# A change to a kernel

A Trainium2 kernel in Tile. Each change is traced through the code before it is run; then its result is given, and at the end why.

## The inputs

From the reference program:

~~~python
D_MODEL = 1024
BATCH = 1
SEQ = 1024
DEPTH = 2
DEC_BATCH = 8
DEC_SEQ = 8
PAST_LEN = 8192
PAGE_SIZE = 128
GM_WIDTH = 1024
GM_GROUPS = 8
GM_GROUP_CH = GM_WIDTH // GM_GROUPS
CHUNK = 128
HEAD_DIM = 64
HEADS_PER_GROUP = 8
DIL_CONFIGS = ((128, 1), (512, 4), (2048, 16))
N_DIL = 3
ATT_QKV_WIDTH = N_DIL * HEADS_PER_GROUP * HEAD_DIM
ATT_OUT_WIDTH = HEADS_PER_GROUP * HEAD_DIM
BAND = 128
ROPE_THETA = 10000.0
RMS_EPS = 1e-6
LN_EPS = 1e-5
NEG = -1e30
kernel_name = 'dilated_gmlp_hybrid_step'
_drawn_inputs = setup_inputs
def setup_inputs(seed: int = 0) -> dict:
    key = jax.random.key(seed)
    ks = jax.random.split(key, 24)
    f32 = jnp.float32
    def nrm(k, shape, scale):
        return scale * jax.random.normal(k, shape, f32)
    in_width = sum(_proj_sizes())
    cshape = lambda win: (DEPTH, DEC_BATCH, min(win, PAST_LEN), 2, HEADS_PER_GROUP, HEAD_DIM)
    return {
        'x_prompt': nrm(ks[0], (BATCH, SEQ, D_MODEL), 1.0),
        'x_sample': nrm(ks[1], (DEC_BATCH, DEC_SEQ, D_MODEL), 1.0),
        'cache_kv_w128': nrm(ks[2], cshape(128), 1.0),
        'cache_kv_w512': nrm(ks[3], cshape(512), 1.0),
        'cache_kv_w2048': nrm(ks[4], cshape(2048), 1.0),
        'c_prompt': nrm(ks[5], (BATCH, D_MODEL), 1.0),
        'c_sample': nrm(ks[6], (DEC_BATCH, D_MODEL), 1.0),
        'w_ada': nrm(ks[7], (DEPTH, D_MODEL, 3 * D_MODEL), 0.5 * D_MODEL ** -0.5),
        'b_ada': nrm(ks[8], (DEPTH, 3 * D_MODEL), 0.01),
        'norm_g': 1.0 + nrm(ks[9], (DEPTH, D_MODEL), 0.05),
        'w_in': nrm(ks[10], (DEPTH, D_MODEL, in_width), D_MODEL ** -0.5),
        'gm_ln_g': 1.0 + nrm(ks[11], (DEPTH, GM_WIDTH), 0.05),
        'gm_ln_b': nrm(ks[12], (DEPTH, GM_WIDTH), 0.02),
        'gm_ws': nrm(ks[13], (DEPTH, GM_GROUPS, CHUNK, CHUNK), CHUNK ** -0.5),
        'gm_bs': 1.0 + nrm(ks[14], (DEPTH, GM_GROUPS, CHUNK), 0.1),
        'w_gm_out': nrm(ks[15], (DEPTH, GM_WIDTH, D_MODEL), GM_WIDTH ** -0.5),
        'w_att_out': nrm(ks[16], (DEPTH, ATT_OUT_WIDTH, D_MODEL), ATT_OUT_WIDTH ** -0.5),
        'w_o': nrm(ks[17], (DEPTH, D_MODEL, D_MODEL), D_MODEL ** -0.5),
        'final_g': 1.0 + nrm(ks[18], (D_MODEL,), 0.05),
    }
def setup_inputs(seed=0):
    import zlib
    import numpy as np
    out = dict(_drawn_inputs(seed))
    spreads = {}
    factors = {'cache_kv_w128': 6.912,
     'cache_kv_w512': 6.9,
     'cache_kv_w2048': 7.074,
     'b_ada': 3.82,
     'gm_ln_b': 2.91,
     'gm_bs': 4.803}
    for name, (base, spread) in spreads.items():
        noise = np.random.default_rng([zlib.crc32(name.encode()), seed]).standard_normal(out[name].shape)
        drawn = base * np.exp(spread * noise) if base else spread * noise
        out[name] = __import__('jax').numpy.asarray(drawn.astype(out[name].dtype))
    for name, factor in factors.items():
        out[name] = (out[name] * factor).astype(out[name].dtype)
    return out
~~~

## The kernel

This version passes the check below. Parts that the changes do not touch are left out, as marked.

~~~python
from collections import deque
from contextlib import ExitStack
import numpy as np
import concourse.bass as bass
import concourse.tile as tile
from concourse import mybir
from concourse._compat import with_exitstack
import concourse._compat as _compat
def _quiet(msg, *args, **kwargs):
    pass
_compat.warn_once_per_call_stack = _quiet
_compat.log.warn_once_per_call_stack = _quiet
try:
    bass.log.warn_once_per_call_stack = _quiet
except Exception:
    pass
FT = mybir.dt.float32
FR = mybir.dt.float32r
AF = mybir.ActivationFunctionType
OP = mybir.AluOpType
AX = mybir.AxisListType
D = 1024
SEQ = 1024
NB = 8
NT = 8
SMP = NB * NT
T = SEQ + SMP
L = 2
PAST = 8192
RMS_EPS = 1e-6
LN_EPS = 1e-5
NEG = -1e30
P0 = (0, 384, 768)
PW = (384, 384, 320)
NP = 3
NSLOT = 21
SLOT = 1152
NH = 8
WARM = 0
XS = 6
RATE = (3.2, 2.8)
SHUF = [(x + 16) % 32 for x in range(32)]
C0 = {"u": 0, "v": 1024, "za": 2048, "q": 3072, "k": 4608, "val": 6144, "zb": 7680, "ga": 8192, "gb": 9216}
CONST = {}
def _col_time():
    c = np.arange(SEQ)
    return 16 * (c % 64) + c // 64
def _group_time(g):
    if g == 2:
        return _col_time()
    x = np.arange(SEQ)
    if g == 1:
        blk, q = x // 128, x % 128
        r4, b, m, i = blk // 2, blk % 2, q // 32, q % 32
        return 16 * (32 * b + i) + r4 + 4 * m
    b, q = x // 128, x % 128
    return 128 * b + 16 * (q % 8) + q // 8
def _head_dim_order():
    p = np.arange(64)
    a, w = p // 32, p % 32
    return (w // 16) * 32 + a * 16 + w % 16
def _chunk_order():
    q = np.arange(128)
    return 16 * (q % 8) + q // 8
def _constants():
    half = 32
    inv = (10000.0 ** (-np.arange(half, dtype=np.float64) / half)).astype(np.float32)
    pos = np.concatenate([_col_time(), np.tile(PAST + np.arange(NT), NB)]).astype(np.float32)
    ang = (inv[:, None] * pos[None, :]).astype(np.float64)
    d = np.tile(_head_dim_order(), 2)
    cos = np.cos(ang)[d % 32].astype(np.float32)
    sin = (np.sin(ang)[d % 32] * np.where(d < 32, -1.0, 1.0)[:, None]).astype(np.float32)
    rope = np.concatenate([cos, sin], axis=1)
    def mask(ok):
        return np.where(ok, 0.0, NEG).astype(np.float32)
    parts = {}
# ... lines 77 to 114 left out
    at, off = {}, 0
    for k, v in parts.items():
        at[k] = (off, v.shape[1])
        off += v.shape[1]
    return rope, np.concatenate(list(parts.values()), axis=1), at
ROPE, PACK, PACK_AT = _constants()
NPACK = PACK.shape[1]
# ... lines 122 to 137 left out
JOBS = _job_list()
def _job_columns(job):
    kind = job[0]
    if kind in ("val", "q", "k"):
        _, g, pr = job
        base = C0[kind] + g * 512 + pr * 128
        if kind == "val":
            return base + np.arange(128)
        d = _head_dim_order()
        return base + np.concatenate([d, 64 + d])
    return C0[kind] + job[1] * 128 + np.arange(128)
class Builder:
    def __init__(self, ctx, tc, a):
# ... lines 151 to 153 left out
        pool = lambda name, bufs, **k: ctx.enter_context(tc.tile_pool(name=name, bufs=bufs, **k))
# ... lines 155 to 159 left out
        self.psum = pool("psum", 1, space=bass.MemoryType.PSUM)
# ... lines 161 to 168 left out
    def nm(self, s):
        self.nname += 1
        return f"{s}{self.nname}"
    def slot(self, shape, dt=FT, name="s"):
        return self.spool.tile(shape, dt, name=self.nm(name), tag="slot")
    def half(self, shape=(128, 384), dt=FT, name="h"):
        return self.hpool.tile(list(shape), dt, name=self.nm(name), tag="half")
    def sm(self, shape, dt=FT, name="m", bufs=2):
        return self.small.tile(list(shape), dt, name=self.nm(name), tag=name, bufs=bufs)
    PB = {"pj": 3, "s": 2, "pt": 1, "o": 1, "mi": 1}
    def ps(self, tag):
        return self.psum.tile([128, 512], FT, name=self.nm("ps" + tag), tag=tag, bufs=self.PB[tag])
    def act(self, dt=FR):
        return self.apool.tile([128, 2, 8, 384], dt, name=self.nm("act"), tag="act")
    def triple(self, n, dt=FT, name="t3"):
        tiles = [self.slot([128, 3, 384], dt, name) for _ in range(-(-n // 3))]
        return [tiles[i // 3][:, i % 3, :] for i in range(n)]
    def pk(self, name):
        o, w = PACK_AT[name]
        return self.pack[:, o:o + w]
    def copy(self, out, in_):
        self.nc.scalar.activation(out, in_, AF.Copy)
    def split(self, hi, lo, src, eng=None):
        self.nc.scalar.activation(hi, src, AF.Copy)
        if eng == "both":
            m = src.shape[-1] // 2
            for e, c in ((self.nc.gpsimd, slice(m)), (self.nc.vector, slice(m, None))):
                e.tensor_tensor(lo[:, c], src[:, c], hi[:, c].bitcast(FT), op=OP.subtract)
        else:
            (eng or self.nc.vector).tensor_tensor(lo, src, hi.bitcast(FT), op=OP.subtract)
    def load(self, out, in_):
        self.nc.sync.dma_start(out, in_)
    def store(self, out, in_, delay=1):
        self.after(lambda: self.nc.sync.dma_start(out, in_), delay)
    def after(self, fn, delay=1):
        self.later.append([delay, fn])
    def run_later(self):
        keep, go = [], []
        for e in self.later:
            e[0] -= 1
            (go if e[0] <= 0 else keep).append(e)
        self.later = keep
        for e in go:
            e[1]()
    def flush_later(self):
        while self.later:
            self.run_later()
    def start_weights(self):
        a, seq = self.a, []
        for l in range(L):
            for j in range(len(JOBS)):
                seq.append(a["win"][l, j])
            for kind in ("B0", "A0", "B1", "O0", "A1", "B2", "O1", "A2", "O2"):
                if kind[0] == "B":
                    seq += [a["watt"][l, i] for i in range(4)]
                else:
                    w = a["wgm"] if kind[0] == "A" else a["wo"]
                    seq += [w[l, c] for c in range(8)]
        self.wseq, self.wraw, self.whl, self.wi = seq, {}, {}, 0
    def w_load(self, n):
        for i in range(self.wi, min(n, len(self.wseq))):
            if i not in self.wraw and i not in self.whl:
                t = self.slot([128, 1024], name="wraw")
                self.load(t, self.wseq[i])
                self.wraw[i] = t
    def w_split(self, i, eng=None):
        if i in self.wraw and i not in self.whl:
            hi = self.slot([128, 1024], FR, "whi")
            lo = self.slot([128, 1024], FR, "wlo")
            self.split(hi, lo, self.wraw.pop(i), eng or self.nc.gpsimd)
            self.whl[i] = (hi, lo)
    def w_get(self, eng=None):
        i = self.wi
        self.w_load(i + 1)
        self.w_split(i, eng)
        r = self.whl.pop(i)
        self.wi += 1
        return r
    def w_ahead(self, eng=None, n=1):
        for i in range(n):
            self.w_split(self.wi + i, eng)
        self.w_load(self.wi + n + 1)
    def half_stream(self, seq, depth=2, ahead=2, engs=(None,)):
        raws = {}
        def raw(i):
            if i < len(seq):
                n = seq[i].shape[-1]
                raws[i] = self.slot([128, n], name="craw")
                self.load(raws[i], seq[i])
        for i in range(ahead):
            raw(i)
        ready = deque()
        n = 0
        for i in range(len(seq)):
            t = raws.pop(i)
            for o in range(0, t.shape[-1], 512):
                hl = self.slot([128, 2, 512], FR, "chl")
                self.split(hl[:, 0], hl[:, 1], t[:, o:o + 512], engs[n % len(engs)])
                n += 1
                if o + 512 == t.shape[-1]:
                    raw(i + ahead)
                ready.append(hl)
                if len(ready) > depth:
                    hl = ready.popleft()
                    yield hl[:, 0], hl[:, 1]
        while ready:
            hl = ready.popleft()
            yield hl[:, 0], hl[:, 1]
    def scores2(self, l):
        nc, a = self.nc, self.a
        sc2 = self.slot([128, 1024], name="sc2")
        self.sc2 = sc2[:, 0:512].rearrange("p (a b) -> p a b", b=128)
        self.swork = sc2[:, 512:1024]
        tiles = {}
        def raw(i):
            if i < 64:
                t = tiles[i] = self.slot([128, 2, 512], name="kq")
                self.load(t[:, 0], a["kc2"][l, i // 8, i % 8])
                q = self.q2_d[l]
                self.load(t[:, 1], bass.AP(tensor=q.tensor, offset=q.offset + i * 512, ap=[[0, 128], [1, 512]]))
        def reduce(i):
            b, r = i // 8, i % 8
            o = self.sc2[:, b // 2, 64 * (b % 2) + 4 * r:64 * (b % 2) + 64]
            pst = list(o.ap[0])[0]
            o = bass.AP(tensor=o.tensor, offset=o.offset, ap=[[pst, 128], [32, 2], [1, 4]])
            nc.vector.tensor_reduce(o, tiles.pop(i)[:, 0].rearrange("p (q h d) -> p q h d", q=2, h=4), axis=AX.X, op=OP.add)
            self.g2_rows = (i + 1) // 8
        raw(0)
# ... lines 297 to 305 left out
    def bg_step(self):
        for q in (self.bgq, self.urgent):
            if q:
                if next(q[0], StopIteration) is StopIteration:
                    q.popleft()
                return True
        return False
    def attending(self):
        return self.att or any(self.pipe)
    def tick(self, n, rate):
        if n == 1:
            self.g2_advance()
        if n >= 1:
            if self.side and next(self.side[0], StopIteration) is StopIteration:
                self.side.popleft()
        if n == 0 and self.attending():
# ... lines 322 to 325 left out
            if self.att:
                self.att_parts(*self.att[0], "q")
        elif n == 1:
            if self.pipe[1]:
                self.att_b(*self.pipe[1])
            if self.att:
                self.att_parts(*self.att[0], "k")
        elif n == 2 and self.pipe[2]:
            self.att_c(*self.pipe[2])
        if self.attending() or self.side:
# ... lines 336 to 341 left out
    def drain(self, more):
        n = 0
        while more():
            self.run_later()
            for i in range(3):
                self.tick(i, 1)
            n += 1
            if n > 3000:
                raise RuntimeError("background work is missing")
        return n
    def hurry(self):
        while self.urgent:
            yield from self.urgent.popleft()
    def idle(self, n):
        yield from self.hurry()
        for _ in range(n):
            yield
    def g2_advance(self):
        if self.g2 is not None and next(self.g2, StopIteration) is StopIteration:
            self.g2 = None
    def busy(self):
        return self.attending() or self.side or self.bgq or self.urgent or self.later or self.g2
    def setup(self):
        nc, a = self.nc, self.a
        self.credit = 0
        ct = self.cpool.tile([128, 8, 9], FT, name="ct")
        self.load(ct, a["cT"])
        self.pack = self.cpool.tile([128, NPACK], FT, name="pack")
        self.mh = self.cpool.tile([128, 4], FT, name="mh")
        nc.vector.memset(self.mh, -0.5)
        self.lnm = self.cpool.tile([128, 4], FT, name="lnm")
        th = self.half(name="cth")[:, :72]
        nc.scalar.activation(th, ct.rearrange("p a b -> p (a b)"), AF.Tanh, scale=0.5)
        sc = self.half(name="csc")[:, :72].rearrange("p (a b) -> p a b", b=9)
        nc.vector.scalar_tensor_tensor(sc, th.rearrange("p (a b) -> p a b", b=9), 1.0, ct, op0=OP.add, op1=OP.mult)
        nc.vector.tensor_scalar(sc, sc, 0.5, None, op0=OP.mult)
        self.chl = self.cpool.tile([128, 8, 18], FR, name="chl")
        self.split(self.chl[:, :, 0:9], self.chl[:, :, 9:18], sc)
        self.ng = self.cpool.tile([128, 3 * L + 1, 8], FT, name="ng")
        self.bada = self.cpool.tile([128, L, 24], FT, name="bada")
        d = lambda shape, name: self.dram.tile(list(shape), FT, name=name, tag=name)
# ... lines 383 to 393 left out
    def late_consts(self):
        a = self.a
        self.load(self.pack, a["pack"])
        self.load(self.ng, a["ngT"])
        self.load(self.bada, a["badaT"])
    def ada(self, l, parts, *how):
        nc = self.nc
        if l not in self.mods:
            m = {}
            m["mod"] = self.cpool.tile([128, 24, 10], FT, name=f"mod{l}", tag=f"mod{l}")
            m["gs"] = self.cpool.tile([128, 8, 9], FT, name=f"gs{l}", tag=f"gs{l}")
            m["gate"] = self.cpool.tile([128, 8, 9], FT, name=f"gate{l}", tag=f"gate{l}")
            self.mods[l] = m
        m = self.mods[l]
        mod = m["mod"]
        st = self.half_stream([self.a["wada"][l, n, kk] for n in parts for kk in range(4)], *how)
        for n in parts:
            ps = self.ps("mi")
            for k in range(8):
                hi, lo = next(st)
                mm = [(18, hi), (9, lo)]
                for w, t in (mm[::-1] if k == 7 else mm):
                    nc.tensor.matmul(ps[0:w, :], self.chl[:, k, 0:w], t, start=(k == 0 and w == 18),
                                     stop=(k == 7 and w == 18))
                yield
            rows = self.slot([128, 512], name="arow")[0:18]
            self.copy(rows, ps[0:18, :])
            yield
            ps = self.ps("mi")
            for j in range(4):
                nc.tensor.matmul(ps[:, j * 10:j * 10 + 10], rows[:, j * 128:j * 128 + 128], self.pk("sela")[0:18, :],
                                 start=True, stop=True)
            nc.vector.tensor_tensor(mod[:, 4 * n:4 * n + 4, :], ps[:, 0:40].rearrange("p (a b) -> p a b", b=10),
                                    self.bada[:, l, 4 * n:4 * n + 4].unsqueeze(2).to_broadcast([128, 4, 10]), op=OP.add)
            if n in (2, 3):
                c = slice(4 * n - 8, 4 * n - 4)
                nc.vector.scalar_tensor_tensor(m["gs"][:, c], mod[:, 4 * n:4 * n + 4, 0:9], 1.0,
                                               self.ng[:, l, c].unsqueeze(2).to_broadcast([128, 4, 9]),
                                               op0=OP.add, op1=OP.mult)
            if n == 5:
                nc.vector.tensor_scalar(m["gate"], mod[:, 16:24, 0:9], 0.25, None, op0=OP.mult)
            yield
    def sumsq(self, x, c, acc, p):
        nc, w = self.nc, PW[p]
        if c == 0:
            nc.scalar.activation(acc[:, :w], x[:, :w], AF.Square)
        else:
            sq = self.half(name="sq")
            nc.scalar.activation(sq[:, :w], x[:, :w], AF.Square)
            nc.vector.tensor_tensor(acc[:, :w], acc[:, :w], sq[:, :w], op=OP.add)
    def rstd(self, acc, p, tag="mi"):
        nc, w = self.nc, PW[p]
        tw = [128, 128, w - 256]
        ps = self.ps(tag)
        for j in range(3):
            nc.tensor.matmul(ps[0:tw[j], 2 * j:2 * j + 2], acc[:, 128 * j:128 * j + tw[j]], self.pk("ones"),
                             start=True, stop=True)
        r = self.sm([128, 4], name="rstd", bufs=3)
        for s, j0, j1 in (((slice(0, 128), 0, 3),) if tw[2] == 128 else ((slice(0, 128), 0, 2), (slice(0, tw[2]), 2, 3))):
            nc.vector.tensor_scalar(r[s, j0:j1], ps[s, 2 * j0:2 * j1:2], 1.0 / D, RMS_EPS, op0=OP.mult, op1=OP.add)
            nc.gpsimd.tensor_tensor(r[s, j0:j1], r[s, j0:j1], self.mh[s, j0:j1], op=OP.pow)
        return r
    def rstd_bc(self, r, p, tag="mi"):
        tw = [128, 128, PW[p] - 256]
        ps = self.ps(tag)
        ident = self.pk("ident")
        for j in range(3):
            s = slice(0, tw[j])
            self.nc.tensor.matmul(ps[:, 128 * j:128 * j + tw[j]], r[s, j:j + 1].to_broadcast([tw[j], 128]), ident[s, s],
                                  start=True, stop=True)
        return ps
    def make_h(self, l, p, x, rbc, h):
# ... lines 466 to 491 left out
    def move_x(self, x, dram, p, out=False):
        for c in range(0, 8, 3):
            n = min(3, 8 - c)
            tile_part = bass.AP(tensor=x[c].tensor, offset=0, ap=[[SLOT, 128], [384, n], [1, PW[p]]])
            dram_part = dram[:, c:c + n, :]
            self.load(*((dram_part, tile_part) if out else (tile_part, dram_part)))
    def warm_up(self, n):
        z = self.slot([128, 512], name="warm")
        self.nc.vector.memset(z, 0.0)
        ps = self.ps("pj")
        for _ in range(n):
            self.nc.tensor.matmul(ps, z[:, 0:128], z, start=True, stop=True)
# ... lines 504 to 508 left out
        def fetch(p):
            self.move_x(xs[p], self.a["xT"][:, :, P0[p]:P0[p] + PW[p]], p)
        def squares(p, c):
            if c == 0:
                accs[p] = self.half(name="acc")
            self.sumsq(xs[p][c], c, accs[p], p)
# ... lines 515 to 528 left out
        for _ in self.ada(0, (0, 2, 1, 3), 3, 4, (self.nc.gpsimd, None) * 10 + (None,) * 12):
# ... lines 530 to 538 left out
        ps = self.ps("pj")
# ... lines 540 to 553 left out
    def w_job(self, eng=None):
        return [t.rearrange("p (k c) -> p k c", c=128) for t in self.w_get(eng)]
# ... lines 556 to 589 left out
        for (o, x), (_, y) in zip(a1, a2):
# ... lines 591 to 596 left out
    def ev_q(self, l, job, p, ps, st):
        self.ev_rope(l, job, p, ps, st)
        if p == 2:
            t = self.cur["q"] = st["t"]
            if job[1] == 2:
                self.after(lambda: self.rows_out(t, self.q2_d[l][:, job[2] * 128:job[2] * 128 + 128]), 2)
    def ev_k(self, l, job, p, ps, st):
        self.ev_rope(l, job, p, ps, st)
        if p == 2:
            self.cur["k"] = st["t"]
            self.cur["st"] = self.sm([128, 32], name="ast", bufs=3)
            u, g = self.cur, job[1]
            self.after(lambda: self.att.extend((u, b) for b in range(8)), 2)
    def ev_val(self, l, job, p, ps, st):
        _, g, pr = job
# ... lines 612 to 623 left out
    def v_transposes(self, u, t, i):
        nc, ident = self.nc, self.pk("ident")
        if i < 2:
            ps = self.ps("mi")
            for j in range(4):
                b = 4 * i + j
                nc.tensor.transpose(ps[:, j * 128:j * 128 + 128], t[:, b * 128:b * 128 + 128], ident)
            self.split(u["v"][i][:, 0, :], u["v"][i][:, 1, :], ps)
        else:
            self.rows_out(t, self.vn_d[u["l"]][u["g"], :, u["pr"] * 128:u["pr"] * 128 + 128])
    def rows_out(self, t, dst):
        ps = self.ps("mi")
        self.nc.tensor.transpose(ps[0:64, 0:128], t[:, SEQ:T], self.pk("ident"))
        v = self.half(name="vnew")[0:64, 0:128]
        self.copy(v, ps[0:64, 0:128])
        self.store(dst, v)
    def nprev(self, g, b):
        return 0 if g == 2 else (b > 0 if g == 0 else b % 2)
# ... lines 642 to 665 left out
        q, k, st = u["q"], u["k"], u["st"]
# ... lines 667 to 676 left out
        mask = self.pk(f"mask{g}")
# ... lines 678 to 693 left out
        ps = self.ps("pt")
# ... lines 695 to 708 left out
        ps = self.ps("o")
# ... lines 710 to 742 left out
        ps = self.ps("mi")
        nc.tensor.transpose(ps[0:32, 0:128], u["st"], self.pk("ident"))
# ... lines 745 to 761 left out
    def combine(self, l, pr, n0):
# ... lines 763 to 766 left out
        self.load(r, bass.AP(tensor=d.tensor, offset=d.offset, ap=[[128, 16], [4096, 3], [2048, 2], [1, 128]]))
# ... lines 768 to 782 left out
        f = self.f_d[l][pr]
        self.store(bass.AP(tensor=f.tensor, offset=f.offset, ap=[[128, 16], [2048, 3], [1, 128]]), e)
        yield
        yield
        y = self.slot([128, SEQ], name="y")
        for c0 in (0, 384, 768):
            w = min(384, SEQ - c0)
            ft = self.slot([128, 3, 384], name="f")
            for g in range(3):
                self.load(ft[:, g, :w], bass.AP(tensor=f.tensor, offset=f.offset + g * 2048 + c0,
                                                ap=[[1024, 2], [0, 64], [1, w]]))
            yield
            for i, g in enumerate((2, 1, 0)):
# ... lines 796 to 798 left out
                else:
                    nc.vector.tensor_tensor(ft[:, g, :w], o, ft[:, g, :w], op=OP.mult)
                    nc.vector.tensor_tensor(y[:, c0:c0 + w], y[:, c0:c0 + w], ft[:, g, :w], op=OP.add)
            yield
        self.y[l, pr] = y
    def tanh_half(self, ps, w):
        th = self.half(name="th")[:, :w]
        self.nc.scalar.activation(th, ps, AF.Tanh, scale=0.5)
        return th
    def silu2(self, ps, w, name="z2"):
        th = self.tanh_half(ps, w)
        z = self.half(name=name)[:, :w]
        self.nc.vector.scalar_tensor_tensor(z, th, 1.0, ps, op0=OP.add, op1=OP.mult)
        return z
    def ev_zb(self, l, job, p, ps, st):
# ... lines 814 to 817 left out
        z = self.silu2(ps, w)
        wp = min(w, SEQ - P0[p])
        s = slice(P0[p], P0[p] + wp)
        self.nc.vector.tensor_tensor(y[:, s], y[:, s], z[:, :wp], op=OP.mult)
        if p == 2:
            self.nc.vector.tensor_copy(self.zbs[:, c, :], z[:, wp:w])
            self.store(self.yb_d[l][c][:, :SEQ], y)
            del self.y[l, c]
            if c == 3:
                del self.cos, self.sin, self.oacc, self.cur
    def ev_g(self, l, c, p, ps, i):
        th = self.tanh_half(ps, PW[p])
        self.store(self.gs_d[l][p][:, c, i, :], th)
    def ev_ga(self, l, job, p, ps, st):
        self.ev_g(l, job[1], p, ps, 0)
    def ev_gb(self, l, job, p, ps, st):
        self.ev_g(l, job[1], p, ps, 1)
    def ev_v(self, l, job, p, ps, st):
        c = job[1]
        if p == 0:
            self.sp[c] = self.slot([128, T], name="sp")
        for o, x in self.group_views(self.sp[c], ps, 0, p):
            self.nc.scalar.activation(o, x, AF.Gelu_apprx_tanh)
        if c == 7 and p == 2:
            self.urgent.append(self.gmlp(l))
    def gmlp(self, l):
        nc, a, ident = self.nc, self.a, self.pk("ident")
        lng, lnb = self.ng[:, L + 1 + l], self.ng[:, 2 * L + 1 + l]
        ones = self.pk("ones")
        sp = self.sp
        off = a["bsP"].offset + l * 1536
        for n in (8, 0, 1, 2, 3, 4, 5, 6, 7):
            if n == 8:
                wsb = self.slot([128, 2, 8, 64], name="wsb")
                wm, bs = wsb[0:64, 0], wsb[:, 1]
                self.load(wm, a["wmS"][l])
                self.load(bs, bass.AP(tensor=a["bsP"].tensor, offset=off + 1024, ap=[[0, 128], [1, 512]]))
            elif n == 0:
                wm = self.slot([128, 8, 128], name="wm")
                self.load(wm, a["wmT"][l])
                bs = self.slot([128, 8, 128], name="bs")
                self.load(bs, bass.AP(tensor=a["bsP"].tensor, offset=off, ap=[[0, 128], [1, 1024]]))
            if n in (8, 0):
                for _ in range(4):
                    yield
                w = 64 if n else 128
                r = slice(0, w)
                mask = self.pk("wsmask")[r] if n else self.pk("wmask")
                nc.vector.tensor_tensor(wm, wm, mask.unsqueeze(1).to_broadcast([w, 8, w]), op=OP.mult)
                yield
                yield
                per = 512 // w
                for i in range(8 // per):
                    ps = self.ps("s")
                    nc.tensor.matmul(ps, ones[r, 0:1].to_broadcast([w, 128]),
                                     wm[:, per * i:per * i + per].rearrange("p a b -> p (a b)"), start=True, stop=True)
                    for c in range(per):
                        o = bs[:, per * i + c]
                        nc.vector.scalar_tensor_tensor(o, ps[:, w * c:w * c + w], lnb[:, per * i + c:per * i + c + 1], o,
                                                       op0=OP.mult, op1=OP.add)
                yield
            rows, tok = (128, slice(128 * n, 128 * n + 128)) if n < 8 else (64, slice(SEQ, T))
            r = slice(0, rows)
            s = [self.ps("s") for _ in range(2)]
            for c in range(8):
                nc.tensor.transpose(s[c // 4][r, 128 * (c % 4):128 * (c % 4) + 128], sp[c][:, tok], ident)
            bn = self.sm([128, 2, 6], name="bn")
            mv = self.sm([128, 4], name="mv")
            for i in range(2):
                nc.vector.bn_stats(bn[r, i], s[i][r])
            nc.vector.bn_aggr(mv[r, 0:2], bn[r].rearrange("p a b -> p (a b)"))
            nc.vector.tensor_scalar(mv[r, 2:3], mv[r, 1:2], LN_EPS, None, op0=OP.add)
            nc.gpsimd.tensor_tensor(mv[r, 3:4], mv[r, 2:3], self.mh[r, 0:1], op=OP.pow)
            yield
            vn = self.slot([128, D], name="vn")
            for i in range(2):
                nc.vector.tensor_scalar(vn[r, 512 * i:512 * i + 512], s[i][r], mv[r, 0:1], mv[r, 3:4],
                                        op0=OP.subtract, op1=OP.mult)
            if n == 8:
                for i in range(2):
                    cs = slice(512 * i, 512 * i + 512)
                    g = self.slot([128, 2, 512], name="lng")
                    for e, x in enumerate((a["lng"], a["lnb"])):
                        self.load(g[r, e], bass.AP(tensor=x.tensor, offset=x.offset + l * D + 512 * i, ap=[[0, rows], [1, 512]]))
                    nc.vector.tensor_tensor(g[r, 0], g[r, 0], vn[r, cs], op=OP.mult)
                    nc.vector.tensor_tensor(g[r, 0], g[r, 0], g[r, 1], op=OP.add)
                    self.store(a["ogm"][l][:, cs], g[r, 0])
            yield
            yield
            o = [self.ps("pt"), self.ps("o")]
            for c in range(8):
                nc.tensor.matmul(o[c // 4][:, 128 * (c % 4):128 * (c % 4) + rows], vn[r, 128 * c:128 * c + 128],
                                 wm[:, c, :], start=True, stop=True)
            for c in range(8):
                nc.vector.scalar_tensor_tensor(sp[c][:, tok], o[c // 4][:, 128 * (c % 4):128 * (c % 4) + rows],
                                               lng[:, c:c + 1], bs[:, c],
                                               op0=OP.mult, op1=OP.add)
            yield
        self.gm_done = True
    def ev_za(self, l, job, p, ps, st):
        self.zz[p] = self.silu2(ps, PW[p], "zz")
    def ev_u(self, l, job, p, ps, st):
        nc, c, w = self.nc, job[1], PW[p]
        self.drain(lambda: not self.gm_done)
        gu = self.half(name="gu")[:, :w]
        nc.scalar.activation(gu, ps, AF.Gelu_apprx_tanh)
        nc.vector.tensor_tensor(gu, gu, self.zz.pop(p), op=OP.mult)
        for o, x in self.group_views(self.sp[c], gu, 0, p):
            nc.vector.tensor_tensor(x, x, o, op=OP.mult)
        self.store(self.ya_d[l][p][:, c, :], gu)
    def sample(self, l):
        nc, a, ident = self.nc, self.a, self.pk("ident")
        whole = self.apool.tile([128, 6144], FR, name=self.nm("qb"), tag="act")
        big = whole[:, 0:1792]
# ... lines 932 to 934 left out
        work = self.swork
        ysb = self.sm([64, 8, SMP], name="ysb", bufs=1)
        for t, d in ((qs, self.qs_d[l]), (kn, self.kn_d[l])):
            self.load(t, d.rearrange("c p t -> p c t"))
        nc.gpsimd.memset(whole[:, 0:1792].bitcast(FT), 0.0)
        nc.vector.memset(whole[:, 1792:3584].bitcast(FT), 0.0)
        pstep = list(big.ap[0])[0]
        def diag(off, ap, h2):
            v = big[64 * h2:64 * h2 + 64]
            return bass.AP(tensor=v.tensor, offset=v.offset + off, ap=[[pstep, 64]] + ap)
        seq = []
        for rg in range(4):
            for x in ("k", "v"):
                for b in (2 * rg, 2 * rg + 1):
                    if x == "v":
                        seq += [a["vc2"][l, b, i] for i in range(4)]
                    seq += [a[x + "c1"][l, b, i] for i in range(2)] + [a[x + "c0"][l, b]]
        st = self.half_stream(seq)
        rows = work[:, 0:408]
        yield from self.idle(10)
        for rg in range(4):
            for b2 in range(2):
                b = 2 * rg + b2
                cols = slice(8 * b, 8 * b + 8)
                for h2 in range(2):
                    for o, ap, src in self.q_places(qs, slice(64 * h2, 64 * h2 + 64), cols, h2):
                        hi, lo = diag(o, ap, h2), diag(o + 32, ap, h2)
                        self.copy(hi, src)
                        nc.vector.tensor_tensor(lo, src, hi.bitcast(FT), op=OP.subtract)
                knh = self.sm([128, 2, 12, 8], FR, name="knh", bufs=1)
                self.split(knh[:, 0], knh[:, 1], kn[:, :, cols])
                yield from self.idle(3)
                s = [self.ps("s") for _ in range(2)]
                for i in range(5):
                    hi, lo = next(st)
                    g = 1 if i < 4 else 0
                    base = 256 * i
                    for kt in range(4):
                        first = i in (0, 4) and kt % 2 == 0
                        last = kt % 2 == 1 and i in (3, 4)
                        c = slice(kt * 128, kt * 128 + 128)
                        mm = [(64, hi), (32, lo)]
                        for m, t in (mm[::-1] if last else mm):
                            nc.tensor.matmul(s[kt // 2][0:m, (g - 1) % 2 * 128:(g - 1) % 2 * 128 + 128],
# ... lines 979 to 989 left out
                for qd in range(2):
                    t = self.sm([32, 280], name="slo", bufs=1)
                    self.copy(t, s[qd][32:64, 0:280])
                    nc.vector.tensor_tensor(rows[64 * b2 + 32 * qd:64 * b2 + 32 * qd + 32, 0:280], s[qd][0:32, 0:280], t,
                                            op=OP.add)
                yield
                yield from self.hurry()
            while self.g2 is not None and self.g2_rows < 2 * rg + 2:
                self.g2_advance()
            pp = self.ps("mi")
            nc.tensor.transpose(pp[:, 0:128], self.sc2[:, rg], ident)
            self.copy(rows[:, 280:408], pp[:, 0:128])
            mx = self.sm([128, 4], name="smx")
            nc.vector.tensor_tensor_reduce(out=rows, in0=rows, in1=self.pk("smask"), scale=1.0, scalar=-3e38,
                                           op0=OP.add, op1=OP.max, accum_out=mx[:, 0:1])
            nc.vector.tensor_scalar(mx[:, 1:2], mx[:, 0:1], -0.125, None, op0=OP.mult)
            nc.scalar.activation(rows, rows, AF.Exp, bias=mx[:, 1:2], scale=0.125, accum_out=mx[:, 2:3])
            nc.vector.reciprocal(mx[:, 3:4], mx[:, 2:3])
            nc.vector.tensor_scalar(rows, rows, mx[:, 3:4], None, op0=OP.mult)
            yield from self.idle(4)
            pp = self.ps("mi")
            for g, o in ((0, 128), (1, 0), (2, 280)):
                nc.tensor.transpose(pp[:, 128 * g:128 * g + 128], rows[:, o:o + 128], ident)
            nc.tensor.transpose(pp[0:24, 384:512], rows[:, 256:280], ident)
            pn = self.half([128, 384], name="pn")
            nn = self.half([128, 384], name="pnn")
# ... lines 1016 to 1018 left out
            for b2 in range(2):
# ... lines 1020 to 1022 left out
                for g in range(3):
                    self.load(vraw[8 * g:8 * g + 8], self.vn_d[l][g, 8 * b:8 * b + 8, :])
                self.split(vw[:, 0], vw[:, 1], vraw)
                for o, src in self.p_places(pt2, pt1, pn, nn, b2):
                    hi, lo = o[0], o[1]
                    self.copy(hi, src)
                    nc.vector.tensor_tensor(lo, src, hi.bitcast(FT), op=OP.subtract)
                yield from self.idle(3)
                ob = self.ps("pt")
                for m, e in ((128, 0), (64, 1)):
# ... lines 1033 to 1063 left out
    def q_places(self, qs, pr, cols, h2):
        out = []
        for g in range(3):
            src = qs[pr, 4 * g:4 * g + 4, cols].rearrange("p (a b) t -> p a b t", b=2)
            out.append((1024 + 256 * g + h2, [[128, 2], [66, 2], [4, 8]], src))
            if g == 1:
                for f in range(2):
                    out.append((16 * f + h2, [[128, 2], [66, 2], [260, 4]], src[:, :, :, 4 * f:4 * f + 4]))
        return out
    def p_places(self, pt2, pt1, pn, nn, b2):
        out = []
        def at(t, off, ap, rows=128):
            pst = list(t.ap[0])[0]
            return [bass.AP(tensor=t.tensor, offset=t.offset + off + e, ap=[[pst, rows]] + ap) for e in (0, 64)]
        src = lambda g: pn[:, 128 * g + 64 * b2:128 * g + 64 * b2 + 64].rearrange("p (q t h) -> p q t h", q=2, h=4)
        out.append((at(pt2, 0, [[32, 2], [132, 8], [1, 4]]), src(2)))
        for f in range(2):
            out.append((at(pt1, 16 * f, [[32, 2], [132, 4], [1, 4]]), src(1)[:, :, 4 * f:4 * f + 4, :]))
        out.append((at(pt1, 512, [[1, 64]]), pn[:, 64 * b2:64 * b2 + 64]))
        out.append((at(pt1, 640, [[1, 64]], 24), nn[0:24, 64 * b2:64 * b2 + 64]))
        return out
    def prep(self, src, nk, p, hi, lo):
        for k0 in range(0, nk, 3):
            n = min(3, nk - k0)
            t = self.slot([128, 3, 384], name="prep")
            self.load(t[:, :n, :PW[p]], src(k0, n))
            yield
            for k in range(k0, k0 + n):
                self.split(hi[k][:, :PW[p]], lo[k][:, :PW[p]], t[:, k - k0, :PW[p]])
                yield
    def products(self, ps, w, ws, hs, nk):
        n = 0
        for k in range(nk):
            for a, b in ((0, 0), (0, 1), (1, 0)):
                self.nc.tensor.matmul(ps[:, :w], ws[a][:, k, :], hs[b][k][:, :w], start=(n == 0), stop=(n == 3 * nk - 1))
                n += 1
    def prep_b(self, l, p, yb):
        t = self.triple(8, FR, "ybh")
        yb[p] = (t[:4], t[4:])
        s = slice(P0[p], P0[p] + PW[p])
        yield from self.prep(lambda k0, n: self.yb_d[l][k0:k0 + n, :, s].rearrange("c p t -> p c t"), 4, p, *yb[p])
# ... lines 1105 to 1110 left out
        def step(n=1):
            self.run_later()
            for _ in range(n):
                if work and next(work[0], StopIteration) is StopIteration:
                    work.popleft()
        pend = {}
        def start(name, gen):
            def run():
                yield from gen
                del pend[name]
                yield
            pend[name] = True
            work.append(run())
        def need(name):
            while name in pend:
                step()
        def prep_a(p):
            t = self.act()
            ya[p] = [[t[:, e, k, :] for k in range(8)] for e in range(2)]
            yield from self.prep(lambda k0, n: self.ya_d[l][p][:, k0:k0 + n, :], 8, p, *ya[p])
        def gate_load(p, c, i, gt):
            if c < 8:
                n = min(3, 8 - c)
                t = self.slot([128, 3, 384], name="gt")
                self.load(t[:, :n, :PW[p]], self.gs_d[l][p][:, c:c + n, i, :])
                for j in range(n):
                    gt[c + j] = t[:, j, :PW[p]]
# ... lines 1138 to 1259 left out
    def run(self):
# ... lines 1261 to 1265 left out
        for l in range(L):
# ... lines 1267 to 1273 left out
            self.oacc = self.apool.tile([128, 6, SEQ], FT, name=self.nm("oacc"), tag="act")
# ... lines 1275 to 1310 left out
INS = ("xT", "cT", "pack", "rope", "ngT", "badaT", "wada", "win", "watt", "wgm", "wo", "lng", "lnb", "wmT", "wmS", "bsP",
       "kc2", "kc1", "kc0", "vc2", "vc1", "vc0")
OUTS = {"oy": (128, 8, T), "ok": (L, 3, 4, 128, T), "ov": (L, 3, 4, 128, T), "ogm": (L, SMP, D)}
@with_exitstack
def kernel_body(ctx: ExitStack, tc: tile.TileContext, aps):
    Builder(ctx, tc, aps).run()
def _layout(x_prompt, x_sample, cache_kv_w128, cache_kv_w512, cache_kv_w2048, c_prompt, c_sample, w_ada, b_ada, norm_g,
# ... lines 1318 to 1347 left out
    bs = f(gm_bs)
    o["bsP"] = cc(np.concatenate([bs[:, :, co].reshape(L, -1), np.tile(bs[:, :, :8], (1, 1, 8)).reshape(L, -1)], axis=1))
# ... lines 1350 to 1364 left out
def kernel(**inputs):
# ... lines 1366 to 1372 left out
    for name in INS:
        x = laid[name]
        arrays[f"in_{name}_dram"] = x
        aps[name] = nc.dram_tensor(f"in_{name}_dram", x.shape, _mybir.dt.from_np(x.dtype), kind="ExternalInput").ap()
    for name, shape in OUTS.items():
        aps[name] = nc.dram_tensor(f"out_{name}_dram", shape, FT, kind="ExternalOutput").ap()
# ... lines 1379 to 1399 left out
~~~

## The check

Each version is built for the chip and then run in the instruction-level simulator with its race detector on. The run must end, and the outputs must be finite and agree with the reference within bounds. A version can fail by a data race, a semaphore race, a deadlock, NaN or inf, wrong values, a read of memory that it has not written, or a refusal by the build. The simulator fills memory that was never written with NaN and refuses most reads of bytes that still belong to an earlier tile. Tile gives a tile its slot at its first write; tiles of one tag take their slots in the order in which the code first writes them, while other ready work may be reordered; a deadlock over slots is found when the kernel is built.

## Change 1, to the kernel above

~~~diff
--- before.py
+++ after.py
@@ -257,6 +257,7 @@
                 self.load(raws[i], seq[i])
         for i in range(ahead):
             raw(i)
+        yield
         ready = deque()
         n = 0
         for i in range(len(seq)):
@@ -268,6 +269,8 @@
                 if o + 512 == t.shape[-1]:
                     raw(i + ahead)
                 ready.append(hl)
+                if n == depth:
+                    yield
                 if len(ready) > depth:
                     hl = ready.popleft()
                     yield hl[:, 0], hl[:, 1]
@@ -407,6 +410,10 @@
         m = self.mods[l]
         mod = m["mod"]
         st = self.half_stream([self.a["wada"][l, n, kk] for n in parts for kk in range(4)], *how)
+        for _ in range(2):
+            next(st)
+            for _ in range(0 if how else 3):
+                yield
         for n in parts:
             ps = self.ps("mi")
             for k in range(8):
@@ -846,38 +853,42 @@
         ones = self.pk("ones")
         sp = self.sp
         off = a["bsP"].offset + l * 1536
-        for n in (8, 0, 1, 2, 3, 4, 5, 6, 7):
+        con = {}
+        def tokens(n):
+            return (slice(0, 128), slice(128 * n, 128 * n + 128)) if n < 8 else (slice(0, 64), slice(SEQ, T))
+        def constants(n):
             if n == 8:
                 wsb = self.slot([128, 2, 8, 64], name="wsb")
                 wm, bs = wsb[0:64, 0], wsb[:, 1]
                 self.load(wm, a["wmS"][l])
                 self.load(bs, bass.AP(tensor=a["bsP"].tensor, offset=off + 1024, ap=[[0, 128], [1, 512]]))
-            elif n == 0:
+            else:
                 wm = self.slot([128, 8, 128], name="wm")
                 self.load(wm, a["wmT"][l])
                 bs = self.slot([128, 8, 128], name="bs")
                 self.load(bs, bass.AP(tensor=a["bsP"].tensor, offset=off, ap=[[0, 128], [1, 1024]]))
-            if n in (8, 0):
-                for _ in range(4):
-                    yield
-                w = 64 if n else 128
-                r = slice(0, w)
-                mask = self.pk("wsmask")[r] if n else self.pk("wmask")
-                nc.vector.tensor_tensor(wm, wm, mask.unsqueeze(1).to_broadcast([w, 8, w]), op=OP.mult)
+            con[n] = wm, bs
+            yield from steps(4)
+            w = 64 if n else 128
+            r = slice(0, w)
+            mask = self.pk("wsmask")[r] if n else self.pk("wmask")
+            nc.vector.tensor_tensor(wm, wm, mask.unsqueeze(1).to_broadcast([w, 8, w]), op=OP.mult)
+            yield from steps(2)
+            per = 512 // w
+            for i in range(8 // per):
+                ps = self.ps("s")
+                nc.tensor.matmul(ps, ones[r, 0:1].to_broadcast([w, 128]),
+                                 wm[:, per * i:per * i + per].rearrange("p a b -> p (a b)"), start=True, stop=True)
+                for c in range(per):
+                    o = bs[:, per * i + c]
+                    nc.vector.scalar_tensor_tensor(o, ps[:, w * c:w * c + w], lnb[:, per * i + c:per * i + c + 1], o,
+                                                   op0=OP.mult, op1=OP.add)
+            yield
+        def steps(n):
+            for _ in range(n):
                 yield
-                yield
-                per = 512 // w
-                for i in range(8 // per):
-                    ps = self.ps("s")
-                    nc.tensor.matmul(ps, ones[r, 0:1].to_broadcast([w, 128]),
-                                     wm[:, per * i:per * i + per].rearrange("p a b -> p (a b)"), start=True, stop=True)
-                    for c in range(per):
-                        o = bs[:, per * i + c]
-                        nc.vector.scalar_tensor_tensor(o, ps[:, w * c:w * c + w], lnb[:, per * i + c:per * i + c + 1], o,
-                                                       op0=OP.mult, op1=OP.add)
-                yield
-            rows, tok = (128, slice(128 * n, 128 * n + 128)) if n < 8 else (64, slice(SEQ, T))
-            r = slice(0, rows)
+        def stats(n):
+            r, tok = tokens(n)
             s = [self.ps("s") for _ in range(2)]
             for c in range(8):
                 nc.tensor.transpose(s[c // 4][r, 128 * (c % 4):128 * (c % 4) + 128], sp[c][:, tok], ident)
@@ -888,7 +899,9 @@
             nc.vector.bn_aggr(mv[r, 0:2], bn[r].rearrange("p a b -> p (a b)"))
             nc.vector.tensor_scalar(mv[r, 2:3], mv[r, 1:2], LN_EPS, None, op0=OP.add)
             nc.gpsimd.tensor_tensor(mv[r, 3:4], mv[r, 2:3], self.mh[r, 0:1], op=OP.pow)
-            yield
+            return s, mv
+        def normalise(n, s, mv):
+            r, _ = tokens(n)
             vn = self.slot([128, D], name="vn")
             for i in range(2):
                 nc.vector.tensor_scalar(vn[r, 512 * i:512 * i + 512], s[i][r], mv[r, 0:1], mv[r, 3:4],
@@ -898,21 +911,37 @@
                     cs = slice(512 * i, 512 * i + 512)
                     g = self.slot([128, 2, 512], name="lng")
                     for e, x in enumerate((a["lng"], a["lnb"])):
-                        self.load(g[r, e], bass.AP(tensor=x.tensor, offset=x.offset + l * D + 512 * i, ap=[[0, rows], [1, 512]]))
+                        self.load(g[r, e], bass.AP(tensor=x.tensor, offset=x.offset + l * D + 512 * i, ap=[[0, 64], [1, 512]]))
                     nc.vector.tensor_tensor(g[r, 0], g[r, 0], vn[r, cs], op=OP.mult)
                     nc.vector.tensor_tensor(g[r, 0], g[r, 0], g[r, 1], op=OP.add)
                     self.store(a["ogm"][l][:, cs], g[r, 0])
-            yield
-            yield
+            return vn
+        def spatial(n, vn):
+            r, tok = tokens(n)
+            wm, bs = con[8 if n == 8 else 0]
+            rows = r.stop
             o = [self.ps("pt"), self.ps("o")]
             for c in range(8):
                 nc.tensor.matmul(o[c // 4][:, 128 * (c % 4):128 * (c % 4) + rows], vn[r, 128 * c:128 * c + 128],
                                  wm[:, c, :], start=True, stop=True)
             for c in range(8):
                 nc.vector.scalar_tensor_tensor(sp[c][:, tok], o[c // 4][:, 128 * (c % 4):128 * (c % 4) + rows],
-                                               lng[:, c:c + 1], bs[:, c],
-                                               op0=OP.mult, op1=OP.add)
+                                               lng[:, c:c + 1], bs[:, c], op0=OP.mult, op1=OP.add)
+        before = None
+        yield from constants(8)
+        for n in (8, 0, 1, 2, 3, 4, 5, 6, 7):
+            sm = stats(n)
             yield
+            if before:
+                spatial(*before)
+            yield
+            before = n, normalise(n, *sm)
+            if n == 8:
+                yield from constants(0)
+            yield from steps(1)
+        yield
+        spatial(*before)
+        yield
         self.gm_done = True
     def ev_za(self, l, job, p, ps, st):
         self.zz[p] = self.silu2(ps, PW[p], "zz")
@@ -951,7 +980,11 @@
                     seq += [a[x + "c1"][l, b, i] for i in range(2)] + [a[x + "c0"][l, b]]
         st = self.half_stream(seq)
         rows = work[:, 0:408]
-        yield from self.idle(10)
+        yield from self.idle(5)
+        next(st)
+        yield from self.idle(5)
+        next(st)
+        yield from self.idle(3)
         for rg in range(4):
             for b2 in range(2):
                 b = 2 * rg + b2
@@ -963,7 +996,7 @@
                         nc.vector.tensor_tensor(lo, src, hi.bitcast(FT), op=OP.subtract)
                 knh = self.sm([128, 2, 12, 8], FR, name="knh", bufs=1)
                 self.split(knh[:, 0], knh[:, 1], kn[:, :, cols])
-                yield from self.idle(3)
+                yield from self.idle(3 if b else 6)
                 s = [self.ps("s") for _ in range(2)]
                 for i in range(5):
                     hi, lo = next(st)
~~~

### Trace

1. The hunks in order.
   - `half_stream` gains a bare `yield` after the `ahead` raw loads, and another when `n == depth`. Tag "slot", tiles `craw` and `chl`.
   - `ada` calls `next(st)` twice before its loop, with 3 bare yields after each when `how` is empty. It touches "slot", and shifts "mi" in time.
   - `gmlp` is cut into `constants`, `steps`, `stats`, `normalise` and `spatial`, with `spatial` one trip late. It touches `wsb`, `wm`, `bs`, `vn`, `lng` (tag "slot"), PSUM tags "s", "pt", "o", and small tags "bn", "mv".
   - `sample` idles 5, primes, idles 5, primes, idles 3.
   - The idle after `knh` becomes 6 for b = 0.

2. Does the priming lose or duplicate a weight half? With the defaults depth=2, ahead=2, the first `next` issues raw(0) and raw(1) and stops at the bare yield. The second pops raw 0. For a 1024-wide row, o=0 makes n=1 and o=512 makes n=2, raw(2) is loaded, and `ready` holds 2. `n == depth` yields None. The third `next` resumes at `len(ready) > depth`, where 2 > 2 is false, takes raw 1, makes n=3, and yields half 0. `n` passes 2 only once, so exactly two None values come out and two primings absorb them. The tail `while ready` empties the rest.

3. The `first_h` call passes `3, 4, (...)`. The first `next` loads four raws. The second stops at n=3, in the first half of raw 1, with `ready` at 3. The third splits half 3, `ready` becomes 4 > 3, and half 0 comes out. `engs[n % len(engs)]` is indexed before `n` grows, so the engine choice is the same. `range(0 if how else 3)` adds no yields here. In `ada`, `hi, lo = next(st)` first runs after the primings, so it never unpacks None.

4. Is some other user of `half_stream` left unprimed? The printed callers are `ada` and `sample`, and both prime twice. `run`, `finish` and others are partly left out and cannot be checked; no printed line shows a third.

5. In `sample` the sequence has (4 rg)(2 b)(3) key tiles plus value tiles, all from inputs `a[...]`, so loading them earlier reads nothing the kernel writes. The first real `hi, lo = next(st)` comes after both primings. The loads of `qs` and `kn` stay ahead of the idles, at the same point relative to their stores. `self.vn_d` is read later than before, which is the safe direction. The extra 3 idles at b=0 touch nothing between `knh` (bufs=1) and its matmuls.

6. `idle` starts with `yield from self.hurry()`, so `gmlp` may now run to its end while the stream holds 2 raws, or 2 raws and 2 `chl`. In the old code the `hurry` at the end of each b2 trip ran with the same 2 raws and 2 `chl` held. The two primings bring no larger stream footprint than that place already had.

7. `gmlp` by hand. `constants(8)` allocates `wsb`, sets `con[8]`, takes 4 steps, applies the mask with w=64 and r=0:64, then per=8 and one "s" tile. Loop n=8: `stats(8)` takes two "s" tiles, writes rows 0:64 and makes mv. Yield; `before` is None. Yield. `normalise(8)` reads both "s" tiles into `vn` and issues the `ogm` stores with the same partition count 64 as the old `rows`. Then `constants(0)`: w=128, per=4, two "s" tiles. Trip n=0: `stats(0)`, then `spatial(8, vn)`. The middle trip n=3: `stats(3)` reads columns 384:512, `spatial(2)` writes 256:384, `normalise(3)`. After n=7, `spatial(7)` runs after the loop and before `self.gm_done = True`. All nine blocks are done once, and `ev_u` waits on that flag.

8. Does the reordering let `stats` read columns already rewritten? `stats(n)` precedes `spatial(n)` always, and `spatial(n-1)` covers other columns. For n=0, `spatial(8)` writes `slice(SEQ, T)`. The values are those of the old order.

9. Names and shapes. `con[8 if n == 8 else 0]` gives `spatial(8)` the 64-row `wm` and `bs[:, c]` of 64 columns, with rows = `r.stop` = 64. For the others it gives 128. `steps` is defined before the first call of the `constants` generator. The local `sm` does not hide `self.sm`. `before` is a non-empty tuple, hence true. The loop re-reads no stale `wm`, since closures take it from `con`.

10. PSUM. "s" has 2 buffers. The pair from `stats(n)` is last read by `normalise(n)`, and between them gmlp asks only for "pt" and "o". `constants(0)` asks for "s" after `normalise(8)` is written in the code, so its slot waits on readers earlier in program order. "pt" and "o" are taken, written and read inside one `spatial` call with no yield. Each matmul there uses start=True and stop=True. The Trainium skill's page "PSUM — Partial Sum Buffer" says that a `first_mm` clears bits of the whole bank but not data, and nothing in these banks accumulates, so neighbours in the bank keep their values. Two engines on one bank are ordered by the builder's bank-level dependencies.

11. Small tiles. "mv" and "bn" have bufs=2, and one pair is live at a time: mv(n) is last read in `normalise(n)`, before `stats(n+1)`. The `pow` on GpSimd reads mv in SBUF, not PSUM, as before.

12. Slots. `sp` holds 8. Old sustained peak of gmlp: `wm`, `bs`, `vn`, so 11. New: `wsb` and vn(8) stay live through `constants(0)`, so `wsb`, `vn`, `wm`, `bs` make 12, and the two `lng` tiles whose stores are delayed can make 14 in code order. Does that close a cycle among 21? The first write of `wm` may wait for a `lng` tile, whose store needs only its own vector results. It may wait for `wsb` or vn(8), whose last user `spatial(8)` needs "pt" and "o", vn(8) and the masked `wsb`, none of which depends on `wm`. Scheduling may run it as ready work. From n=1 on, `wsb` is dead and the count is 11 again.

13. The remaining route is through other users. An attention unit that asks for "s" between `stats(n)` and `normalise(n)` waits for `vn` to be written. If that unit also writes a "slot" tile before `vn` in code order, the two wait on each other. The old code had one yield in that window; the new has two. The lines of `att_a`, `att_b` and `tick` that would decide this are left out. When gmlp is run by `hurry`, the suspended sample has already copied out its own `s` pair by `self.copy(t, s[qd][32:64, 0:280])` and the following add, so that route does not close.

14. Timing of `ada`. Six more yields delay it by six steps, and gmlp now takes about 43 yields where it took 50. `mods` is filled in the same call and "mi" is requested after the primings. The drains that finish it before `gate` is used lie in left-out lines of `run`; `drain` stops only at 3000.

15. Weighing. Values, shapes, token order and priming counts all close. The riskiest new access is `spatial(8)` reading `wsb` and vn(8) after `constants(0)` has claimed two more slots; `wm, bs = con[8 if n == 8 else 0]` keeps the right tiles, and nothing in that call depends on the later ones. A deadlock over "slot" or "s" is the only fault left, and no printed line produces it. The forecast is that the version passes.

Verdict before the run: it passes the check (chance of passing: 76 in 100).

### Result

The version deadlocked.

~~~text
DeadlockException: Deadlock detected!
Tile bs1870_11762 (needed by I-11763, InstDMACopy from kernel.py::200) is waiting for a slot of tag 'slot' of pool 'slots' (bufs=21); all of that tag's slots are held by chl1844_11544, chl1846_11565, craw1843_11534, craw1847_11568, lng1867_11750, lng1868_11755, sc21205_7085, sp1675_10222, sp1697_10369, sp1721_10589, sp1744_10806, sp1764_10956, sp1786_11105, sp1802_11235, sp1824_11381, vn1866_11747, whi1855_11683, wlo1856_11684, wm1869_11760, wraw1857_11687, wsb1851_11626.
Tile pss1881_11851 (needed by I-11853, InstMatmult from kernel.py::894) is waiting for a slot of tag 's' of pool 'psum' (bufs=2); all of that tag's slots are held by pss1874_11814, pss1875_11820.
If the tiles on a line above must be live at the same time, raise bufs= for their tag or give some of them another tag.
  line 1412, in kernel: with _tile.TileContext(nc) as tc:
~~~

## Trying a fix

Tile `bs1870` of `constants(0)` waits at its load; all 21 slots are held. In gmlp these are eight `sp`, `wsb1851`, `vn1866`, `lng1867`, `lng1868` and `wm1869`; outside it `sc2`, two `chl`, two `craw`, `whi`, `wlo`, `wraw`. `bs` would be the 22nd. The `lng` stores are delayed by one step, so they stand behind that load on the sync queue. `pss1881`, by its place the pair of `stats(0)`, waits for `pss1874` and `pss1875`, likely those of `constants(0)`, whose readers update `bs`. `spatial(8)`, which frees `wsb` and `vn`, stands behind on TensorE. The change's call of `constants(0)` before `spatial(8)` closes the cycle. A repair has to place both the stores and `spatial(8)` ahead of `constants(0)`. Yields alone would release only the `lng` tiles. The later blocks keep their overlap.

~~~diff
--- before.py
+++ after.py
@@ -938,4 +938,8 @@
             before = n, normalise(n, *sm)
             if n == 8:
+                yield from steps(2)
+                spatial(*before)
+                before = None
+                yield
                 yield from constants(0)
             yield from steps(1)
~~~

The `lng` stores and `spatial(8)` now precede the loads of `wm` and `bs`, so four gmlp tiles can be released first; beside the other sixteen holders, `wm` and `bs` make 18. `before = None` keeps block 8 from running twice. What remains is the wider window between `stats(n)` and `normalise(n)`: with `vn` of the block before still held, another request for "s" could block TensorE. No tile of an attention unit is named in the message, which makes a request from one less likely. Chance of passing: 77 in 100.

The patched version passed the check.

The run confirms that the patched version builds and passes; it was not run on a chip. The patch cures the cycle and gives up only the overlap of block 8. "A repair has to place both the stores and `spatial(8)` ahead" is more than the runs show: the stores alone would free two slots, which was not tried. That `pss1874` and `pss1875` belong to `constants(0)` is inferred. The wider window before `normalise(n)` stays, unmended.

## Why change 1 failed

The deciding rule, from the task's statement of Tile, is that a tile gets its slot at its first write, in code order within its tag. A build whose releases all stand behind such a write therefore cannot go on. That the builder kept the order of the sync queue and of TensorE here is inferred from the message.

Before the change, `spatial`'s work for block 8 and several yields stood ahead of the first writes of `wm` and `bs`. The deferred `ogm` stores had gone out, and `wsb` and `vn` had had their last readers.

On a chip. The build stops while the instructions are being ordered, so no program exists and nothing reaches a chip.

The trace in hindsight. Step 12 went wrong. It reached 14 tiles for `gmlp`, then closed with "Scheduling may run it as ready work" and "whose store needs only its own vector results". It never added the other holders: `sc2`, a stream's two `craw` and two `chl`, and the weights' `whi`, `wlo` and `wraw`. Those 8 make 22 against `NSLOT = 21`. Nor did it ask what stands ahead of `spatial(8)` and of the stores in code order.

Step 10 said that the "s" slots of `constants(0)` wait on earlier readers. It missed that their own readers need `bs`, so `stats(0)` cannot pass. Step 13 was therefore wrong to call other users the remaining route. Step 15 repeated the fault: that nothing in `spatial(8)` depends on the later tiles is true of the data but leaves out the order on TensorE, and its claim that no printed line produces a deadlock is false.

Step 6 compared the stream's footprint only with an old place, not with the new `gmlp` peak. The printed `store`, `w_split`, `half_stream` and the order of calls in `gmlp` allowed this count; that all the tiles are live together is shown by the message. The priming counts of steps 2 and 3 and the 43 against 50 yields of step 14 are right.

To carry over. When a software pipeline moves a tile's last reader or deferred store behind the first writes of new tiles of the same tag, add up every holder of that tag, background streams included, and follow what each release stands behind on its engine.
